# A change to a kernel

A Trainium2 kernel in raw Bass. Each change is traced through the code before it is run; then its result is given, and at the end why.

## The inputs

From the reference program:

~~~python
D_MODEL = 1024
BATCH = 1
SEQ = 256
DEPTH = 2
HEAD_DIM = 64
N_Q_HEADS = 8
N_KV_HEADS = 2
GQA_GROUP = N_Q_HEADS // N_KV_HEADS
ATTN_WIDTH = N_Q_HEADS * HEAD_DIM
KV_WIDTH = N_KV_HEADS * HEAD_DIM
QKV_COLS = ATTN_WIDTH + 2 * KV_WIDTH
CONV_WIDTH = D_MODEL - ATTN_WIDTH
IN_COLS = QKV_COLS + 3 * CONV_WIDTH
D_FF = 2752
BLOCK = 128
WINDOW = 128
N_BUCKETS = 32
MAX_DISTANCE = 128
GRID_W = 64
ROPE_THETA = 10000.0
SHORT_K = 3
HYENA_EMB = 33
HYENA_FILTER_WIDTH = 64
HYENA_MIN_DECAY = math.log(1e-2) / 0.3
HYENA_MAX_DECAY = math.log(1e-2) / 1.5
EPS = 1e-6
NEG_INF = -1e30
N_EVEN = (DEPTH + 1) // 2
N_ODD = DEPTH // 2
N_HEADS = D_MODEL // HEAD_DIM
A_HEADS = N_HEADS // 2
A_BRANCHES = ((128, 1), (512, 4), (2048, 16))
B_HEADS = N_HEADS - A_HEADS
B_Q_RANK = D_MODEL // 4
IDX_HEADS = 8
IDX_DIM = 32
TOPK_MAX = 256
C_HEADS = N_HEADS
C_KV_HEADS = C_HEADS // 8
C_WINDOW = 128
D_FF_2 = 2816
NUM_BUCKETS = 32
MAX_DISTANCE_2 = 2048
N_EVEN_2 = (DEPTH + 1) // 2
def setup_inputs(seed=0):
    out = dict(first_inputs(seed))
    for name, value in second_inputs(seed + 1).items():
        if name != "x":
            out[name + "_2"] = value
    return out
def setup_inputs(seed=0):
    import zlib
    import numpy as np
    out = dict(_drawn_inputs(seed))
    spreads = {}
    factors = {'rel_table': 2.869,
     'a_qk_g': 8.0,
     'a_sink': 8.0,
     'b_conv_b': 5.644,
     'c_qk_g': 8.0,
     'd_conv_b': 3.372,
     'd_f_b1': 3.349,
     'd_f_b2': 3.477,
     'd_f_b3': 3.146,
     'd_f_freq': 4.665,
     'final_g_2': 2.867,
     'hyb_cq_g_2': 4.24,
     'swa_sinks_2': 4.274}
    for name, (base, spread) in spreads.items():
        noise = np.random.default_rng([zlib.crc32(name.encode()), seed]).standard_normal(out[name].shape)
        drawn = base * np.exp(spread * noise) if base else spread * noise
        out[name] = __import__('jax').numpy.asarray(drawn.astype(out[name].dtype))
    for name, factor in factors.items():
        out[name] = (out[name] * factor).astype(out[name].dtype)
    return out
~~~

## The kernel

This version passes the check below. Parts that the changes do not touch are left out, as marked.

~~~python
import math
from contextlib import ExitStack
import numpy as np
import concourse.bass as bass
from concourse import mybir
F32 = mybir.dt.float32
BF16 = mybir.dt.bfloat16
ALU = mybir.AluOpType
ACT = mybir.ActivationFunctionType
AX = mybir.AxisListType
P = 128
D = 1024
KD = D // P
S = 256
TT = S // P
NFF = 22
FPAD = NFF * P
HD = 64
# ... lines 19 to 21 left out
SCALE = HD ** -0.5
# ... lines 23 to 26 left out
MODR = 4
AHEAD = 2
LAG = 2
# ... lines 30 to 47 left out
PAR_AT, PAR_W = offsets(PAR)
CST_AT, CST_W = offsets(CST)
CST0_AT, CST0_W = offsets(CST0)
STAGES = [("ffn", 66), ("ab", 26), ("ffn", 66), ("ffn", 66), ("cd", 26), ("ffn", 66),
          ("ffn", 66), ("hy", 33), ("ffn", 66), ("ffn", 66), ("sw", 18), ("ffn", 66)]
FIRST = []
# ... lines 54 to 60 left out
    cut = [len(blocks) * s // slots for s in range(slots + 1)]
    return [blocks[cut[s]:cut[s + 1]] for s in range(slots)]
MOD_AT = {0: [[]] + spread(2, 8, 20) + [[]], 2: [[]] + spread(8, 11, 20) + [[]],
# ... lines 64 to 66 left out
    if kind in ("ab", "cd"):
# ... lines 68 to 74 left out
MIXERS = {
    "ab": dict(chunks=18, values={5}, heads=attention_heads("ab")),
    "cd": dict(chunks=18, values={5}, heads=attention_heads("cd")),
    "hy": dict(chunks=23, values={8, 9, 10, 11, 18, 19, 20, 21},
# ... lines 79 to 84 stand in the diff
        def sb(name, shape, dt=F32):
            return ctx.enter_context(nc.sbuf_tensor(name, shape, dt))
        def sem(name):
            return ctx.enter_context(nc.semaphore(name))
# ... lines 89 to 91 left out
        modw = sb("modw", [P, MODR, D])
        condb = sb("condb", [P, D])
        macc = sb("macc", [P, 2, KD])
        ones = sb("ones", [P, P])
        x = sb("x", [P, KD, S])
        sq = sb("sq", [P, KD, S])
        proj = sb("proj", [P, 23, S])
# ... lines 99 to 105 left out
        biasT = sb("biasT", [P, 16, 384])
# ... lines 107 to 110 left out
        rs = sb("rs", [P, S])
        gu = sb("gu", [P, 2, 2, S])
        rsT = sb("rsT", [P, TT])
        rsI = sb("rsI", [P, TT])
        prob = sb("prob", [P, 2, TT, S])
        probT = sb("probT", [P, 2, TT * S])
        mx = sb("mx", [P, 2, TT])
        nbias = sb("nbias", [P, 2, TT])
        den = sb("den", [P, 2, TT])
# ... lines 120 to 132 stand in the diff
        zc = qb
        neg_sink = sb("neg_sink", [P, 24])
        spare = proj[:].rearrange("p c s -> p (c s)")
# ... lines 136 to 148 left out
        sqh = sq
# ... lines 150 to 153 left out
        acc = ctx.enter_context(nc.psum_tensor("acc", [P, 4 * 512], F32))
        pw = [ctx.enter_context(nc.psum_tensor(f"pw{i}", [P, 512], F32)) for i in range(LAG + 1)]
        pssq = ctx.enter_context(nc.psum_tensor("pssq", [P, 512], F32))
        def sink_col(i):
            o = PAR_AT["sinkA"][0]
            return par_s[:, o + i:o + i + 1]
        def pa(name, i=0, w=1, rows=P):
            o, _ = PAR_AT[name]
            return par_s[0:rows, o + i:o + i + w]
        def cs(name, i=0, w=None, rows=P):
            o, full = CST_AT[name]
            return cst_s[0:rows, o + i:o + i + (full if w is None else w)]
# ... lines 166 to 168 left out
        accv = acc[:].rearrange("p (k s) -> p k s", s=S)
        land_load = [sem(f"land_load{i}") for i in range(LAND)]
        hi_ready, lo_ready = sem("hi_ready"), sem("lo_ready")
        triple_used = sem("triple_used")
        mod_load = [sem(f"mod_load{i}") for i in range(MODR)]
        mod_used = sem("mod_used")
        cond_in = sem("cond_in")
        taps_out = sem("taps_out")
        sums_set = sem("sums_set")
        spectrum_ready = sem("spectrum_ready")
# ... lines 179 to 185 stand in the diff
        scaled, sum_ready, rsT_mm, rsT_ready = sem("scaled"), sem("sum_ready"), sem("rsT_mm"), sem("rsT_ready")
        sq_ready, ssq_ready = sem("sq_ready"), sem("ssq_ready")
        affine_ready, h_hi_ready, h_ready = sem("affine_ready"), sem("h_hi_ready"), sem("h_ready")
        gu_ready, silu_done, gated_ready = sem("gu_ready"), sem("silu_done"), sem("gated_ready")
        a_hi_ready, act_ready = sem("a_hi_ready"), sem("act_ready")
        x_updated, acc_done = sem("x_updated"), sem("acc_done")
        proj_mm, proj_evac = sem("proj_mm"), sem("proj_evac")
        mix_mm, mix_dve, mix_act = sem("mix_mm"), sem("mix_dve"), sem("mix_act")
        qk_ready, mask_ready = sem("qk_ready"), sem("mask_ready")
# ... lines 195 to 200 stand in the diff
        nf = np_ = nh = 0
        for i, (kind, _) in enumerate(STAGES):
            if kind == "ffn":
                ffn_no[i] = nf
                nf += 1
# ... lines 206 to 212 stand in the diff
        BIAS_IN = {"ab": 16, "hy": 48, "sw": 64}
        ROOT = {}
        for i, (kind, _) in enumerate(STAGES):
            ROOT["norm", i] = len(ROOT) + 1
            if kind == "cd":
# ... lines 218 to 223 left out
        def seen(kind, tt):
            return P if kind in ("hy", "sw") and tt == 0 else S
        block = ctx.enter_context(nc.Block())
        @block.sync
        def _(sp):
# ... lines 229 to 249 left out
            sp.dma_start(par_s[:, PAR_FIRST:PAR_W], par[:, PAR_FIRST:PAR_W]).then_inc(rest_in, 16)
            sp.dma_start(oh_s[0:33, :], cst0[0:33, 0:HOT]).then_inc(cst0_in, 16)
# ... lines 252 to 257 stand in the diff
                        load_triple(t, t % LAND)
                    if i == 0 and n == 1:
                        sp.dma_start(cst_s[:], cst).then_inc(cst_in, 16)
                    if i == 2 and n == 0:
                        sp.wait_ge(ssq_ready, 3)
                        sp.dma_start(late_s, cst0[:, HOT:CST0_W]).then_inc(decay_in, 16)
            sp.wait_ge(affine_ready, KD * (6 + 1))
            sp.dma_start(out, h).then_inc(out_saved, 16)
            sp.wait_ge(out_saved, 16)
        @block.gpsimd
# ... lines 268 to 275 stand in the diff
            pool.wait_ge(rows_saved, 64)
            for sets, before in (([(0, 0, 8)], None), ([(1, 0, 8), (2, 8, 8)], "cd"), ([(3, 0, 16)], "hy")):
                if before is not None:
                    pool.wait_ge(scores_ready, head_no[STAGE_OF[before]] + len(MIXERS[before]["heads"]))
                for which, at, count in sets:
                    pool.dma_start(biasT[:, at:at + count, :],
                                   bass.AP(scratch, which * 16 * 512, [[1, P], [512, count], [1, 384]])
                                   ).then_inc(bias_in, 16)
            pool.wait_ge(bias_in, 64)
        @block.tensor
        def _(pe):
            mm = nc.tensor.matmul
            def await_triple(t, blocks=3):
                pe.wait_ge(lo_ready, 3 * t + blocks)
            def product(o, lhs, rhs, start, stop):
                mm(o, lhs[0], rhs[0], start=start, stop=False, skip_group_check=True)
                mm(o, lhs[0], rhs[1], start=False, stop=False, skip_group_check=True)
                return mm(o, lhs[1], rhs[0], start=False, stop=stop, skip_group_check=True)
            def weights(t, b, i, j, n=P):
                return [r[:, t % RING, b, i * n + j.start:i * n + j.stop] for r in (ring_hi, ring_lo)]
            def hidden(k, j=slice(0, S)):
                return [h_hi[:, k, j], h_lo[:, k, j]]
# ... lines 298 to 327 left out
            def sumsq_of_sum(n):
                pe.wait_ge(sum_ready, n - 5)
                mm(pssq[:, 0:S], ones[:], sq[:, 0, :], start=True, stop=True).then_inc(ssq_ready, 1)
            def turn_root(n):
                pe.wait_ge(root_ready, ROOT["norm", n])
                for tt in range(TT):
                    m = mm(pssq[:, tt:tt + 1], rs[0:1, tt * P:(tt + 1) * P], ones[0:1, 0:1], start=(tt == 0), stop=True,
                           skip_group_check=True)
                m.then_inc(rsT_mm, 1)
# ... lines 337 to 427 left out
            def attention(i, kind):
# ... lines 429 to 465 left out
                def values(n):
                    qc, a, kc, vc, bias, masked, _, oc = heads[n]
# ... lines 468 to 472 left out
                    for kt in range(TT):
                        q0 = S - seen(kind, 0) if kt else 0
                        m = mm(acc[64 * a:64 * a + 64, o + q0:o + S], proj[:, vc, kt * P + 64 * a:kt * P + 64 * a + 64],
                               probT[:, g % 2, kt * S:(kt + 1) * S - q0], start=(kt == 0), stop=(kt == TT - 1),
                               skip_group_check=True)
# ... lines 478 to 485 left out
            def project_out(i, kind):
                lead = STAGES[i][1] - KD
                pe.wait_ge(o_evac, (head_no[i] + len(MIXERS[kind]["heads"])) // 2)
                for j in range(KD):
                    c = lead + j
                    t = FIRST[i] + c // 3
                    await_triple(t, c % 3 + 1)
                    for k in range(KD):
                        m = product(accv[:, j, :], weights(t, c % 3, k, slice(0, P)), hidden(k),
                                    start=(k == 0 and j % 2 == 0), stop=(k == KD - 1))
                        if k == 0 and j in (2, 4, 6):
# ... lines 497 to 502 stand in the diff
                if step == 2:
                    pe.wait_ge(spectrum_ready, 1)
# ... lines 505 to 511 stand in the diff
                pe.wait_ge(mix_dve, 4)
                for tt in range(TT):
                    for ct in range(4):
                        o = tt * 512 + ct * P
                        m = nc.tensor.transpose(acc[:, o:o + P], zc[:, ct, tt * P:(tt + 1) * P], cs("ident"))
# ... lines 517 to 520 left out
                for ct in range(4):
                    o = pw[ct // 2][:, (ct % 2) * S:(ct % 2 + 1) * S]
                    for n, (src, tab) in enumerate(((YR, "Ci"), (YN, "Si"))):
                        for jt in range(TT):
                            m = mm(o, src[:, jt, ct * P:(ct + 1) * P], cs(tab, jt * S, S),
                                   start=(n == jt == 0 and ct % 2 == 0), stop=(n == 1 and jt == TT - 1),
                                   skip_group_check=True)
                m.then_inc(mix_mm, 1)
            def indexer(i):
# ... lines 530 to 551 left out
                for r in range(4):
                    tt, hc = r // 2, r % 2
                    pe.wait_ge(mix_act, 2 + r)
                    for b in range(4):
# ... lines 556 to 562 stand in the diff
                    sumsq(i)
                if kind == "ffn":
                    ffn(i)
                    continue
# ... lines 567 to 577 stand in the diff
                    for c in range(5):
                        m = mm(accv[:, c, :], cs("rot"), proj[:, c, :], start=(c % 2 == 0), stop=True, skip_group_check=True)
# ... lines 580 to 584 left out
                project_out(i, kind)
            sumsq(NSTAGE)
# ... lines 587 to 593 stand in the diff
            def bias_rows():
                act.wait_ge(rest_in, 16)
                for which, n in enumerate((8, 8, 8, 16)):
                    act.wait_ge(filt_mm, which + 1)
                    fn(f_rows[0:n, which, :], acc[0:n, which * 512:(which + 1) * 512], ACT.Copy, scale=8.0).then_inc(rows_ready, 1)
            def filter_layer(l):
                act.wait_ge(filt_dve, l + 1)
                fn(fh(l), ft(0), ACT.Sin).then_inc(filt_act, 1)
# ... lines 602 to 607 left out
            def inverse_root(dst, src, scale, step):
                act.wait_ge(mix_mm, step)
                fn(dst, src, ACT.Ln, scale=scale, bias=eps_col[:, 0:1]).then_inc(ln_done, 1)
                inverse_roots.append(step)
                act.wait_ge(ln_done, len(inverse_roots))
                fn(dst, dst, ACT.Exp, scale=-0.5).then_inc(root_ready, 1)
# ... lines 614 to 616 left out
            def squares(n):
                for k in range(KD):
                    act.wait_ge(x_updated if n else x_in, KD * (n - 1) + k + 1 if n else 16)
                    fn(sq[:, k, :], x[:, k, :], ACT.Square).then_inc(sq_ready, 1)
            def norm_deferred(n):
                kind = STAGES[n][0]
                warm(ACT.Sqrt)
                late = STAGES[n - 1][0] == "ffn"
                if late:
# ... lines 626 to 632 stand in the diff
                        for q in (k - 1, k):
                            fn(sq[:, q, :], x[:, q, :], ACT.Square).then_inc(sq_ready, 1)
                if late:
                    split_high(AFTER[n - 1] - 1 + AHEAD, blocks=(2,))
                if kind == "ffn":
# ... lines 638 to 662 left out
            def split_high(t, blocks=range(3)):
                if t >= NT:
                    return
                act.wait_ge(land_load[t % LAND], 16 * (t // LAND + 1))
                if t >= RING:
                    act.wait_ge(triple_used, t - RING + 1)
                for b in blocks:
                    fn(ring_hi[:, t % RING, b, :], land[:, t % LAND, b, :], ACT.Copy).then_inc(hi_ready, 1)
            def silu(f, j):
                if deferred(i):
                    act.wait_ge(scaled, (f - 4) * NFF + j + 1)
                    fn(sig[:, j % 2, :], sig[:, j % 2, :], ACT.Silu).then_inc(silu_done, 1)
                else:
                    act.wait_ge(gu_ready, f * NFF + j + 1)
                    fn(sig[:, j % 2, :], pw[j % (LAG + 1)][:, 0:S], ACT.Silu).then_inc(silu_done, 1)
                act.wait_ge(gated_ready, f * NFF + j + 1)
                fn(a_hi[:, j % (LAG + 1), :], act_in[:, j % 2, :], ACT.Copy).then_inc(a_hi_ready, 1)
                if j < NFF - 1 and (j or not deferred(i)):
                    split_high(FIRST[i] + j + AHEAD)
# ... lines 682 to 693 stand in the diff
                        if i == 2 and j - 1 in LAYER_AT:
                            filter_layer(LAYER_AT.index(j - 1))
# ... lines 696 to 699 left out
                for c in range(MIXERS[kind]["chunks"]):
                    if c % 3 == 0:
                        split_high(FIRST[i] + c // 3 + AHEAD)
                    if kind == "cd" and c == 7:
                        root("filter", norm_c)
# ... lines 705 to 713 stand in the diff
                    inverse_root(rs[:], accv[:, 0, :], 1.0 / 256, 7)
                    act.wait_ge(mix_mm, 8)
                    fn(qb[:].rearrange("p c s -> p (c s)"), acc[:, 1024:2048], ACT.Copy)
                    fn(proj[:, 12:14, :].rearrange("p c s -> p (c s)"), acc[:, 0:512], ACT.Copy)
                    act.wait_ge(rsT_ready, 1)
# ... lines 719 to 728 left out
                heads = MIXERS[kind]["heads"]
                for n in range(len(heads) + 1):
                    g = head_no[i] + n
                    if n < len(heads):
# ... lines 733 to 736 left out
                        for tt in range(TT):
                            w = seen(kind, tt)
                            ins = fn(prob[:, g % 2, tt, 0:w], pw[g % 2][:, tt * S:tt * S + w], ACT.Exp, scale=SCALE,
                                     bias=nbias[:, g % 2, tt:tt + 1], accum_out=den[:, g % 2, tt:tt + 1])
# ... lines 741 to 754 left out
        def _(dve):
            v = nc.vector
            steps = [0]
            def done(ins):
                steps[0] += 1
                ins.then_inc(dve_step, 1)
                dve.wait_ge(dve_step, steps[0])
# ... lines 762 to 764 left out
            def reciprocal(dst, src, scale):
                done(v.tensor_scalar(dst, src, scale, EPS, ALU.mult, ALU.add))
                v.reciprocal(dst, dst).then_inc(recip_ready, 1)
            def sinks():
# ... lines 769 to 855 left out
            def norm(n):
# ... lines 857 to 872 left out
                for k in range(KD + 2):
# ... lines 874 to 876 left out
                    if k >= 2 and n < NSTAGE:
                        c = k - 2
                        dve.wait_ge(h_hi_ready, KD * n + c + 1)
                        if n < 6:
                            ins = v.scalar_tensor_tensor(h_lo[:, c, :], h[:, c, :], modT[:, 3 * n, c:c + 1], h_hi[:, c, :],
                                                         ALU.add, ALU.subtract)
                        else:
                            ins = v.tensor_tensor(h_lo[:, c, :], h[:, c, :], h_hi[:, c, :], ALU.subtract)
# ... lines 885 to 887 left out
            def split_low(t, blocks=range(3)):
                if t >= NT:
                    return
                for b in blocks:
                    dve.wait_ge(hi_ready, 3 * t + b + 1)
                    v.tensor_tensor(ring_lo[:, t % RING, b, :], land[:, t % LAND, b, :], ring_hi[:, t % RING, b, :],
                                    ALU.subtract).then_inc(lo_ready, 1)
            def split_output(c, n):
                done(v.tensor_copy(h_hi[:, c:c + n, :], sq[:, c:c + n, :]))
                done(v.tensor_tensor(h_lo[:, c:c + n, :], sq[:, c:c + n, :], h_hi[:, c:c + n, :], ALU.subtract))
# ... lines 898 to 922 left out
            def ffn(i):
# ... lines 924 to 951 left out
                gated(NFF - 1)
            def head_norms(i, kind, step):
# ... lines 954 to 962 stand in the diff
                for c in range(5):
                    v.tensor_tensor(sqh[:, c, :], accv[:, c, :], cs("sin"), ALU.mult)
                    ins = v.tensor_tensor(proj[:, c, :], proj[:, c, :], cs("cos"), ALU.mult)
                done(ins)
                v.tensor_tensor(proj[:, 0:5, :], proj[:, 0:5, :], sqh[:, 0:5, :], ALU.add).then_inc(qk_ready, 1)
            def short_conv(dst, src, w, b, n):
                for c in range(n):
                    ins = v.tensor_scalar(dst[:, c, :], src[:, c, :], pa(w, n + c), pa(b, c), ALU.mult, ALU.add)
                done(ins)
                for c in range(n):
                    ins = v.scalar_tensor_tensor(dst[:, c, 1:S], src[:, c, 0:S - 1], pa(w, c), dst[:, c, 1:S], ALU.mult, ALU.add)
                done(ins)
                for c in range(n):
# ... lines 976 to 987 stand in the diff
                v.tensor_tensor(zc[:], ucv[:, 4:8, :], ucv[:, 8:12, :], ALU.mult).then_inc(mix_dve, 1)
                dve.wait_ge(mix_mm, 5)
                UR = acc[:, 0:1024].rearrange("p (t c) -> p t c", t=TT)
                UI = acc[:, 1024:2048].rearrange("p (t c) -> p t c", t=TT)
# ... lines 992 to 998 left out
                for c in range(4):
                    ins = v.scalar_tensor_tensor(sq[:, 4 + c, :], zc[:, c, :], pa("skip", c),
# ... lines 1001 to 1005 left out
            def topk(i):
# ... lines 1007 to 1009 left out
                for k in range(2):
                    ins = v.scalar_tensor_tensor(sqh[:, k, :], proj[:, 12 + k, :], pa("hcq", k), rs[:], ALU.mult, ALU.mult)
# ... lines 1012 to 1015 left out
                for r in range(4):
                    tt, hc = r // 2, r % 2
                    dve.wait_ge(mix_act, 3 + r)
                    for b in range(4):
                        ins = v.scalar_tensor_tensor(msk[:, tt, :], relu[:, r % 2, b, :], widx[:, tt, 4 * hc + b:4 * hc + b + 1],
# ... lines 1021 to 1033 left out
            def attention(i, kind):
                heads = MIXERS[kind]["heads"]
# ... lines 1036 to 1061 left out
                for n in range(len(heads) + 3):
# ... lines 1063 to 1067 left out
                    if m >= 1 and m % 2 == 1 and m < len(heads):
                        g = head_no[i] + m
                        dve.wait_ge(pv_done, g + 1)
                        o = 1024 + (g // 2 % 2) * 512
# ... lines 1072 to 1077 stand in the diff
                    if (g, k) == (0, KD - 1):
                        dve.wait_ge(par_in, 16)
                    mod_block(g, k)
                    if (g, k) == (1, 3):
                        dve.wait_ge(ssq_ready, 1)
                        done(v.tensor_scalar(rs[:], pssq[:, 0:S], 1.0 / D, EPS, ALU.mult, ALU.add))
                        v.reciprocal(rs[:], rs[:]).then_inc(recip_ready, 1)
            for i, (kind, blocks) in enumerate(STAGES):
                norm(i)
                if kind == "ab":
                    sinks()
                if kind == "ffn":
# ... lines 1090 to 1095 stand in the diff
                        project_evac(i, kind)
                    for t in range(FIRST[i], FIRST[i] + (0 if deferred(i) else early)):
                        split_low(t + AHEAD)
# ... lines 1099 to 1107 stand in the diff
                        hyena(i)
                    if kind == "hy":
                        topk(i)
                    for t in range(FIRST[i] + early + AHEAD, AFTER[i]):
# ... lines 1112 to 1117 left out
def _constants():
# ... lines 1119 to 1159 left out
    seen = (d <= 128).astype(int) + (d % 4 == 0) + (d % 16 == 0)
    seen = np.where(rel > 0, 0, seen)
# ... lines 1162 to 1188 left out
        put(name, np.concatenate([a[src][0].T, a[src][0].T], axis=0))
# ... lines 1190 to 1207 left out
def _stream(a):
# ... lines 1209 to 1211 left out
    def tiles(w):
        n = w.shape[1] // P
        return w.reshape(KD, P, n, P).transpose(2, 1, 0, 3).reshape(n, P, D)
    def ffn(t, w1, w3, w2):
# ... lines 1216 to 1224 left out
    def heads(w, axis, n):
        shape = list(w.shape)
        shape[axis:axis + 1] = [n, HD]
        return np.take(w.reshape(shape), halves(n), axis=axis).reshape(w.shape)
    order = iter(((0, 0), (0, 1), (1, 0), (1, 1)))
    order2 = iter(((0, 0), (0, 1), (1, 0), (1, 1)))
    for i, (kind, _) in enumerate(STAGES):
        t = FIRST[i]
        if kind == "ffn":
            e = next(order if i < 6 else order2)
            s = "" if i < 6 else "_2"
            ffn(t, a["ffn_w1" + s][e], a["ffn_w3" + s][e], a["ffn_w2" + s][e])
            continue
# ... lines 1238 to 1244 stand in the diff
            aux = np.zeros((1, P, D), f)
            aux[0, :, 0:512] = a["hyb_wq_idx_2"][0].reshape(2, P, 256).transpose(1, 0, 2).reshape(P, 512)
            aux[0, :, 512:576] = w[:, 2848:2856].reshape(KD, P, 8).transpose(1, 0, 2).reshape(P, 64)
            parts = [tiles(np.concatenate([w[:, :2816]] + [w[:, 2816:2848]] * 4, axis=1)),
                     a["hyb_wq_b_2"][0].reshape(2, P, 512).transpose(1, 0, 2).reshape(1, P, D), aux,
# ... lines 1250 to 1256 stand in the diff
            flat[at:at + len(part)] = part
            at += len(part)
        assert at - 3 * t == STAGES[i][1]
# ... lines 1260 to 1278 left out
~~~

## The check

Each version is built for the chip and then run in the instruction-level simulator with its race detector on. The run must end, and the outputs must be finite and agree with the reference within bounds. A version can fail by a data race, a semaphore race, a deadlock, NaN or inf, wrong values, a read of memory that it has not written, or a refusal by the build. The simulator fills memory that was never written with NaN and refuses most reads of bytes that still belong to an earlier tile.

## Change 1, to the kernel above

~~~diff
--- before.py
+++ after.py
@@ -79,6 +79,14 @@
                heads=attention_heads("hyA") + attention_heads("hyB")),
     "sw": dict(chunks=10, values={9}, heads=attention_heads("sw")),
 }
+PAIRS = {
+    "ab": [(18 + c, 4, 5, (c, c + 4), (c, c + 4), c) for c in range(4)],
+    "sw": [(c, 8, 9, (c, c + 8), (8 + c, 16 + c), c) for c in range(8)],
+}
+CHUNKS = {
+    "ab": [0, 1, 2, 3, 4, 5] + [c + g for g in range(4) for c in (10, 14, 6)],
+    "sw": [8, 9] + list(range(8)),
+}
 def build(nc, stream, wmod, par, cst, cst0, xT, crow, out):
     scratch = nc.dram_tensor("bias_rows", (4, 16, 512), F32)
     with ExitStack() as ctx:
@@ -120,13 +128,20 @@
         esink = sb("esink", [P, 2, TT])
         KR = sb("KR", [P, TT, 512])
         KI = sb("KI", [P, TT, 512])
+        nb = sb("nb", [P, 2, 4])
+        dn = sb("dn", [P, 2, 4])
+        es = sb("es", [P, 2, 4])
         msk = sb("msk", [P, TT, S])
-        zeros = sb("zeros", [P, 512], BF16)
         top8 = sb("top8", [P, 2, 8])
         widx = sb("widx", [P, TT, 8])
         warmed = sb("warmed", [1, 1])
         eps_col = sb("eps_col", [P, 1])
         h = proj[:, 0:KD, :]
+        o_hi = modw[:].rearrange("p k n -> p (k n)")[:, 0:KD * P].bitcast(BF16).rearrange("p (k s) -> p k s", s=S)
+        o_lo = modw[:].rearrange("p k n -> p (k n)")[:, KD * P:2 * KD * P].bitcast(BF16).rearrange("p (k s) -> p k s", s=S)
+        pb = [prob[:], KR[:].rearrange("p t (a s) -> p t a s", a=2)]
+        def backwards(c):
+            return bass.AP(proj[:].tensor, proj[:, c, P - 1:P].offset, [[proj[:].ap[0][0], P], [P, TT], [-1, P]])
         oh_s = biasT[:].rearrange("p h c -> p (h c)")[:, 0:HOT]
         late_s = sq[:].rearrange("p k s -> p (k s)")[:, 0:CST0_W - HOT]
         wide = biasT[:].rearrange("p h c -> p (h c)")
@@ -179,7 +194,7 @@
         decay_in = sem("decay_in")
         mod_done = sem("mod_done")
         par_in, rest_in, cst_in, cst0_in, x_in = sem("par_in"), sem("rest_in"), sem("cst_in"), sem("cst0_in"), sem("x_in")
-        zeros_set = sem("zeros_set")
+        ones_set = sem("ones_set")
         cond_done = sem("cond_done")
         filt_mm, filt_dve, filt_act = sem("filt_mm"), sem("filt_dve"), sem("filt_act")
         rows_ready, rows_saved, bias_in = sem("rows_ready"), sem("rows_saved"), sem("bias_in")
@@ -195,6 +210,9 @@
         scores_ready, nb_ready, exp_done, p_ready = sem("scores_ready"), sem("nb_ready"), sem("exp_done"), sem("p_ready")
         pT_ready, ptb_ready, pv_done, o_evac = sem("pT_ready"), sem("ptb_ready"), sem("pv_done"), sem("o_evac")
         dve_step = sem("dve_step")
+        pair_s, pair_b, pair_e, pair_n = sem("pair_s"), sem("pair_b"), sem("pair_e"), sem("pair_n")
+        pair_t, pair_c, pair_v = sem("pair_t"), sem("pair_c"), sem("pair_v")
+        pair_oh, pair_o, conv_done = sem("pair_oh"), sem("pair_o"), sem("conv_done")
         recip_ready, root_ready, ln_done = sem("recip_ready"), sem("root_ready"), sem("ln_done")
         out_saved = sem("out_saved")
         ffn_no, proj_no, head_no = {}, {}, {}
@@ -206,7 +224,12 @@
             else:
                 proj_no[i], head_no[i] = np_, nh
                 np_ += MIXERS[kind]["chunks"]
-                nh += len(MIXERS[kind]["heads"])
+                nh += 0 if kind in PAIRS else len(MIXERS[kind]["heads"])
+        pair_no, n_pairs = {}, 0
+        for i, (kind, _) in enumerate(STAGES):
+            if kind in PAIRS:
+                pair_no[i] = n_pairs
+                n_pairs += len(PAIRS[kind])
         NSTAGE = len(STAGES)
         STAGE_OF = {kind: i for i, (kind, _) in enumerate(STAGES)}
         AFTER = [FIRST[i] + -(-blocks // 3) for i, (_, blocks) in enumerate(STAGES)]
@@ -252,6 +275,8 @@
             for i, (kind, blocks) in enumerate(STAGES):
                 mods = MOD_AT[i] if i in MOD_AT else []
                 for n, t in enumerate(range(FIRST[i] + AHEAD, AFTER[i] + AHEAD)):
+                    if n == 1 and i in MOD_AT and i and STAGES[i - 1][0] != "ffn":
+                        sp.wait_ge(triple_used, FIRST[i])
                     for g, k in mods[n] if n < len(mods) else []:
                         load_mod(g, k)
                     if t < NT:
@@ -268,8 +293,7 @@
         def _(pool):
             g = nc.gpsimd
             g.memset(eps_col[:], EPS)
-            g.memset(ones[:], 1.0)
-            g.memset(zeros[:], 0.0).then_inc(zeros_set, 1)
+            g.memset(ones[:], 1.0).then_inc(ones_set, 1)
             pool.wait_ge(rows_ready, 4)
             for which, n in enumerate((8, 8, 8, 16)):
                 pool.dma_start(scratch[which, 0:n, :], f_rows[0:n, which, :]).then_inc(rows_saved, 16)
@@ -497,6 +521,137 @@
                             m.then_inc(acc_done, 1)
                     if c % 3 == 2 or j == KD - 1:
                         m.then_inc(triple_used, 1)
+            def bank_of(kind, n):
+                if kind == "sw" and n < 6:
+                    return (pw[0][:], pw[1][:], acc[:, 0:512], acc[:, 512:1024], acc[:, 1024:1536], acc[:, 1536:2048])[n]
+                return (pw[0][:], pw[1][:])[n % 2]
+            def chunk(i, kind, n):
+                t, b = FIRST[i] + n // 3, n % 3
+                bank = bank_of(kind, n)
+                await_triple(t, b + 1)
+                if kind == "ab" and n >= 2:
+                    pe.wait_ge(proj_evac, proj_no[i] + n - 1)
+                if kind == "sw" and n >= 6:
+                    pe.wait_ge(proj_evac, proj_no[i] + (1, 6, 7, 8)[n - 6])
+                if CHUNKS[kind][n] in MIXERS[kind]["values"]:
+                    for tt in range(TT):
+                        for k in range(KD):
+                            m = product(bank[:, tt * P:(tt + 1) * P], hidden(k, slice(tt * P, (tt + 1) * P)),
+                                        weights(t, b, k, slice(0, P)), start=(tt == 0 and k == 0), stop=(k == KD - 1))
+                            if n and b == tt == k == 0:
+                                m.then_inc(triple_used, 1)
+                else:
+                    for k in range(KD):
+                        if n == 0:
+                            pe.wait_ge(h_ready, KD * i + k + 1)
+                        m = product(bank[:, 0:S], weights(t, b, k, slice(0, P)), hidden(k),
+                                    start=(k == 0), stop=(k == KD - 1))
+                        if n and b == k == 0:
+                            m.then_inc(triple_used, 1)
+                m.then_inc(proj_mm, 1)
+            def pair_scores(i, kind, p):
+                qc, kc, vc, bias, _, oc = PAIRS[kind][p]
+                g = pair_no[i] + p
+                if g:
+                    pe.wait_ge(pair_b, g)
+                for tt in range(TT):
+                    w = seen(kind, tt)
+                    for a in range(2):
+                        m = mm((pw[2], pssq)[a][:, tt * S:tt * S + w], proj[64 * a:64 * a + 64, qc, tt * P:(tt + 1) * P],
+                               proj[64 * a:64 * a + 64, kc, 0:w], start=(tt == 0), stop=True, skip_group_check=True)
+                m.then_inc(pair_s, 1)
+            def pair_turn(i, kind, p):
+                g = pair_no[i] + p
+                pe.wait_ge(pair_n, g + 1)
+                if g:
+                    pe.wait_ge(pair_c, g)
+                for a in range(2):
+                    for kt in range(TT):
+                        for tt in range(TT):
+                            if kt * P >= seen(kind, tt):
+                                continue
+                            o = a * 512 + kt * S + tt * P - (S - seen(kind, 0) if kt else 0)
+                            m = mm(acc[:, o:o + P], pb[g % 2][:, a, tt, kt * P:(kt + 1) * P], cs("anti"),
+                                   start=(kt == tt == 0), stop=True, skip_group_check=True)
+                m.then_inc(pair_t, 1)
+            def pair_values(i, kind, p):
+                qc, kc, vc, bias, _, oc = PAIRS[kind][p]
+                g = pair_no[i] + p
+                pe.wait_ge(pair_c, g + 1)
+                if g >= 2:
+                    pe.wait_ge(pair_o, g - 1)
+                o = 1024 + g % 2 * 512
+                for kt in range(TT):
+                    q0 = S - seen(kind, 0) if kt else 0
+                    for a in range(2):
+                        m = mm(acc[64 * a:64 * a + 64, o + q0:o + S], proj[:, vc, kt * P + 64 * a:kt * P + 64 * a + 64],
+                               probT[:, a, kt * S:(kt + 1) * S - q0], start=(kt == 0), stop=(kt == TT - 1),
+                               skip_group_check=True)
+                m.then_inc(pair_v, 1)
+            def merge(i, kind):
+                lead, last = STAGES[i][1] - KD, PAIRS[kind][-1][-1]
+                first = [k for k in range(KD) if k != last]
+                g = pair_no[i] + len(PAIRS[kind])
+                def out(j, ks):
+                    n = lead + j
+                    t, b = FIRST[i] + n // 3, n % 3
+                    await_triple(t, b + 1)
+                    for k in ks:
+                        m = product(accv[:, j, :], weights(t, b, k, slice(0, P)), [o_hi[:, k, :], o_lo[:, k, :]],
+                                    start=(k == first[0] and j % 2 == 0), stop=(k == last))
+                        if k == first[0] and j == 0 and lead % 3 == 0:
+                            m.then_inc(triple_used, 1)
+                        if k == first[0] and j in (2, 4, 6):
+                            m.then_inc(acc_done, 1)
+                    if last in ks and (b == 2 or j == KD - 1):
+                        m.then_inc(triple_used, 1)
+                pe.wait_ge(pair_o, g - 1)
+                if kind == "ab":
+                    pe.wait_ge(conv_done, 4)
+                out(0, first)
+                out(1, first)
+                pe.wait_ge(pair_o, g)
+                out(0, [last])
+                out(1, [last])
+                for j in range(2, KD):
+                    out(j, first + [last])
+            def mixer_sw(i):
+                for n in range(6):
+                    if n == 3:
+                        sumsq_of_sum(i)
+                    chunk(i, "sw", n)
+                turn_root(i)
+                pe.wait_ge(rsT_ready, 2)
+                pe.wait_ge(bias_in, 64)
+                for p in range(10):
+                    if p < 4:
+                        chunk(i, "sw", 6 + p)
+                    if p < 8:
+                        pe.wait_ge(proj_evac, proj_no[i] + (2, 3, 4, 5, 7, 8, 9, 10)[p])
+                        pair_scores(i, "sw", p)
+                    if p >= 2:
+                        pair_values(i, "sw", p - 2)
+                    if 1 <= p <= 8:
+                        pair_turn(i, "sw", p - 1)
+                merge(i, "sw")
+            def mixer_ab(i):
+                for n in range(7):
+                    chunk(i, "ab", n)
+                head_norms(1)
+                for n in range(7, 11):
+                    chunk(i, "ab", n)
+                pe.wait_ge(qk_ready, 1)
+                pe.wait_ge(bias_in, 16)
+                for p in range(6):
+                    if p < 4:
+                        pair_scores(i, "ab", p)
+                        for n in range(11 + 2 * p, min(13 + 2 * p, 18)):
+                            chunk(i, "ab", n)
+                    if p >= 2:
+                        pair_values(i, "ab", p - 2)
+                    if 1 <= p <= 4:
+                        pair_turn(i, "ab", p - 1)
+                merge(i, "ab")
             def head_norms(step):
                 if step == 1:
                     pe.wait_ge(rows_ready, 4)
@@ -505,7 +660,7 @@
                 pe.wait_ge(mix_dve, step)
                 for c in range(5):
                     m = mm(accv[:, c, :], cs("blk"), sqh[:, c, :], start=(c % 2 == 0), stop=True, skip_group_check=True)
-                    if c == 0:
+                    if c == 0 and step == 2:
                         m.then_inc(triple_used, 1)
                 m.then_inc(mix_mm, 1)
             def long_conv():
@@ -556,7 +711,7 @@
                         m = mm(acc[:, b * 512:b * 512 + S], proj[32 * b:32 * b + 32, 12 + hc, tt * P:(tt + 1) * P],
                                proj[32 * b:32 * b + 32, 22, :], start=True, stop=True)
                     m.then_inc(mix_mm, 1)
-            pe.wait_ge(zeros_set, 1)
+            pe.wait_ge(ones_set, 1)
             sumsq(0)
             for i, (kind, blocks) in enumerate(STAGES):
                 if i and not deferred(i):
@@ -567,11 +722,14 @@
                 if kind == "ab":
                     pe.wait_ge(cst_in, 16)
                     filter_start()
+                    mixer_ab(i)
+                    continue
+                if kind == "sw":
+                    mixer_sw(i)
+                    continue
                 if kind == "cd":
                     filter_spectrum()
                 project(i, kind)
-                if kind == "ab":
-                    head_norms(1)
                 if kind == "cd":
                     head_norms(2)
                     pe.wait_ge(mix_dve, 3)
@@ -587,7 +745,7 @@
         @block.scalar
         def _(act):
             fn = nc.scalar.activation
-            act.wait_ge(zeros_set, 1)
+            act.wait_ge(ones_set, 1)
             fn(warmed[:], ones[0:1, 0:1], ACT.Silu)
             act.wait_ge(cond_in, 16)
             fn(condb[:], condb[:], ACT.Silu).then_inc(cond_done, 1)
@@ -626,7 +784,7 @@
                     split_high(AFTER[n - 1] - 1 + AHEAD, blocks=(0, 1))
                 for k in range(KD):
                     act.wait_ge(x_updated, KD * (n - 1) + k + 1)
-                    if k == 0 and STAGES[n - 1][0] != "ffn":
+                    if k == 0 and STAGES[n - 1][0] not in PAIRS and STAGES[n - 1][0] != "ffn":
                         act.wait_ge(triple_used, AFTER[n - 1])
                     fn(h_hi[:, k, :], x[:, k, :], ACT.Copy, scale=pa("ng2", (n - 6) * KD + k)).then_inc(h_hi_ready, 1)
                     if k % 2:
@@ -682,12 +840,83 @@
             squares(0)
             root(("norm", 0), rs[:])
             split_high(0)
+            def pair_exp(i, kind, p):
+                sinks, g = PAIRS[kind][p][4], pair_no[i] + p
+                act.wait_ge(pair_b, g + 1)
+                for a in range(2):
+                    for tt in range(TT):
+                        q, w = 2 * a + tt, seen(kind, tt)
+                        fn(pb[g % 2][:, a, tt, 0:w], pb[g % 2][:, a, tt, 0:w], ACT.Exp, scale=-1.0, bias=nb[:, g % 2, q:q + 1],
+                           accum_out=dn[:, g % 2, q:q + 1])
+                for a in range(2):
+                    ins = fn(es[:, g % 2, 2 * a:2 * a + 2], nb[:, g % 2, 2 * a:2 * a + 2], ACT.Exp, bias=sink_col(sinks[a]))
+                ins.then_inc(pair_e, 1)
+            def pair_copy(i, kind, p):
+                g, w = pair_no[i] + p, seen(kind, 0) + S
+                act.wait_ge(pair_t, g + 1)
+                if g:
+                    act.wait_ge(pair_v, g)
+                for a in range(2):
+                    ins = fn(probT[:, a, 0:w], acc[:, a * 512:a * 512 + w], ACT.Copy)
+                ins.then_inc(pair_c, 1)
+            def pair_out(i, kind, p):
+                g, oc = pair_no[i] + p, PAIRS[kind][p][-1]
+                act.wait_ge(pair_v, g + 1)
+                o = 1024 + g % 2 * 512
+                fn(o_hi[:, oc, :], acc[:, o:o + S], ACT.Copy).then_inc(pair_oh, 1)
+            def mixer_sw(i):
+                t = FIRST[i] + 2
+                split_high(t)
+                split_high(t + 1)
+                for p in range(11):
+                    if p >= 3:
+                        pair_out(i, "sw", p - 3)
+                    if p < 8:
+                        pair_exp(i, "sw", p)
+                    if 1 <= p <= 8:
+                        pair_copy(i, "sw", p - 1)
+                    if p in (1, 3, 5):
+                        split_high(t + 2 + p // 2)
+                split_high(t + 5)
+            def mixer_ab(i):
+                t = FIRST[i] + 2
+                def evac(n):
+                    act.wait_ge(proj_mm, proj_no[i] + n + 1)
+                    fn(proj[:, CHUNKS["ab"][n], :], pw[n % 2][:, 0:S], ACT.Copy).then_inc(proj_evac, 1)
+                for n in range(7):
+                    if n % 3 == 0:
+                        split_high(t + n // 3)
+                    evac(n)
+                inverse_root(sqh[:, 0:5, :], accv[:, 0:5, :], 1.0 / HD, 1)
+                for n in range(7, 11):
+                    evac(n)
+                    if n == 9:
+                        split_high(t + 3)
+                for p in range(7):
+                    if p < 4:
+                        for n in range(11 + 2 * p, min(13 + 2 * p, 18)):
+                            evac(n)
+                    if p >= 3:
+                        pair_out(i, "ab", p - 3)
+                    if p < 4:
+                        pair_exp(i, "ab", p)
+                    if 1 <= p <= 4:
+                        pair_copy(i, "ab", p - 1)
+                    if p < 3:
+                        split_high(t + 4 + p)
+                split_high(t + 7)
+                split_high(t + 8)
             for i, (kind, blocks) in enumerate(STAGES):
                 norm(i)
                 if i == 0:
                     split_high(1)
                 if kind == "ab":
                     bias_rows()
+                    mixer_ab(i)
+                    continue
+                if kind == "sw":
+                    mixer_sw(i)
+                    continue
                 if kind == "ffn":
                     for j in range(NFF):
                         silu(ffn_no[i], j)
@@ -705,9 +934,8 @@
                     if not deferred(i):
                         act.wait_ge(proj_mm, proj_no[i] + c + 1)
                         fn(proj[:, c, :], pw[c % 2][:, 0:S], ACT.Copy).then_inc(proj_evac, 1)
-                if kind in ("ab", "cd"):
-                    inverse_root(sqh[:, 0:5, :], accv[:, 0:5, :], 1.0 / HD, 1 if kind == "ab" else 2)
                 if kind == "cd":
+                    inverse_root(sqh[:, 0:5, :], accv[:, 0:5, :], 1.0 / HD, 2)
                     act.wait_ge(mix_mm, 4)
                     fn(ztok.rearrange("p t c -> p (t c)"), acc[:, 0:1024], ACT.Copy).then_inc(mix_act, 1)
                 if kind == "hy":
@@ -954,9 +1182,16 @@
                 dve.wait_ge(proj_evac, proj_no[i] + 5)
                 v.tensor_tensor(sqh[:, 0:5, :], proj[:, 0:5, :], proj[:, 0:5, :], ALU.mult).then_inc(mix_dve, 1)
                 r = sqh[:, 0:5, :]
+                if kind == "ab":
+                    split_low(FIRST[i] + 3)
                 dve.wait_ge(root_ready, ROOT[kind])
                 g = "aqg" if kind == "ab" else "cqg"
-                v.scalar_tensor_tensor(proj[:, 0:4, :], proj[:, 0:4, :], pa(g, 0), r[:, 0:4, :], ALU.mult, ALU.mult)
+                if kind == "ab":
+                    for c in range(4):
+                        v.scalar_tensor_tensor(backwards(18 + c), proj[:, c, :].rearrange("p (t s) -> p t s", t=TT), pa(g, 0),
+                                               r[:, c, :].rearrange("p (t s) -> p t s", t=TT), ALU.mult, ALU.mult)
+                else:
+                    v.scalar_tensor_tensor(proj[:, 0:4, :], proj[:, 0:4, :], pa(g, 0), r[:, 0:4, :], ALU.mult, ALU.mult)
                 return v.scalar_tensor_tensor(proj[:, 4, :], proj[:, 4, :], pa(g, 1), r[:, 4, :], ALU.mult, ALU.mult)
             def rope():
                 dve.wait_ge(mix_mm, 3)
@@ -976,12 +1211,6 @@
                     ins = v.scalar_tensor_tensor(dst[:, c, 0:S - 1], src[:, c, 1:S], pa(w, 2 * n + c), dst[:, c, 0:S - 1],
                                                  ALU.mult, ALU.add)
                 done(ins)
-            def gated_conv(i):
-                dve.wait_ge(proj_evac, proj_no[i] + 18)
-                done(v.tensor_tensor(zc[:], proj[:, 10:14, :], proj[:, 14:18, :], ALU.mult))
-                short_conv(sq[:, 4:8, :], zc, "bcw", "bcb", 4)
-                done(v.tensor_tensor(sq[:, 4:8, :], sq[:, 4:8, :], proj[:, 6:10, :], ALU.mult))
-                split_output(4, 4)
             def hyena(i):
                 dve.wait_ge(proj_evac, proj_no[i] + 18)
                 short_conv(ucv, proj[:, 6:18, :], "dcw", "dcb", 12)
@@ -1072,6 +1301,101 @@
                         oc = heads[m][7]
                         done(v.tensor_copy(h_hi[:, oc, :], acc[:, o:o + S]))
                         v.tensor_tensor(h_lo[:, oc, :], acc[:, o:o + S], h_hi[:, oc, :], ALU.subtract).then_inc(o_evac, 1)
+            def pair_bias(i, kind, p):
+                bias, sinks, g = PAIRS[kind][p][3], PAIRS[kind][p][4], pair_no[i] + p
+                dve.wait_ge(pair_s, g + 1)
+                if g >= 2:
+                    dve.wait_ge(pair_t, g - 1)
+                for a in range(2):
+                    for tt in range(TT):
+                        q, w = 2 * a + tt, seen(kind, tt)
+                        ins = v.tensor_tensor_reduce(pb[g % 2][:, a, tt, 0:w], (pw[2], pssq)[a][:, tt * S:tt * S + w],
+                                                     biasT[:, bias[a], (1 - tt) * P:(1 - tt) * P + w], -SCALE,
+                                                     neg_sink[:, sinks[a]:sinks[a] + 1], ALU.add, ALU.min,
+                                                     nb[:, g % 2, q:q + 1])
+                ins.then_inc(pair_b, 1)
+            def pair_normal(i, kind, p):
+                g = pair_no[i] + p
+                dve.wait_ge(pair_e, g + 1)
+                done(v.tensor_tensor(dn[:, g % 2, :], dn[:, g % 2, :], es[:, g % 2, :], ALU.add))
+                done(v.reciprocal(dn[:, g % 2, :], dn[:, g % 2, :]))
+                for a in range(2):
+                    for tt in range(TT):
+                        q, w = 2 * a + tt, seen(kind, tt)
+                        ins = v.tensor_scalar(pb[g % 2][:, a, tt, 0:w], pb[g % 2][:, a, tt, 0:w], dn[:, g % 2, q:q + 1], None, ALU.mult)
+                ins.then_inc(pair_n, 1)
+            def pair_out(i, kind, p):
+                g, oc = pair_no[i] + p, PAIRS[kind][p][-1]
+                dve.wait_ge(pair_oh, g + 1)
+                o = 1024 + g % 2 * 512
+                v.tensor_tensor(o_lo[:, oc, :], acc[:, o:o + S], o_hi[:, oc, :], ALU.subtract).then_inc(pair_o, 1)
+            def mixer_sw(i):
+                t, n0 = FIRST[i] + 2, proj_no[i]
+                def evac(n):
+                    dve.wait_ge(proj_mm, n0 + n + 1)
+                    bank = (pw[0][:], pw[1][:], acc[:, 0:512], acc[:, 512:1024], acc[:, 1024:1536], acc[:, 1536:2048])[n] if n < 6 else pw[n % 2][:]
+                    c = CHUNKS["sw"][n]
+                    if n == 1:
+                        for tt in range(TT):
+                            ins = v.tensor_scalar(proj[:, c, tt * P:(tt + 1) * P], bank[:, tt * P:(tt + 1) * P], rsT[:, tt:tt + 1],
+                                                  None, ALU.mult)
+                    elif n == 0:
+                        ins = v.tensor_tensor(proj[:, c, :], bank[:, 0:S], rs[:], ALU.mult)
+                    else:
+                        ins = v.tensor_tensor(backwards(c), bank[:, 0:S].rearrange("p (t s) -> p t s", t=TT),
+                                              rs[:].rearrange("p (t s) -> p t s", t=TT), ALU.mult)
+                    ins.then_inc(proj_evac, 1)
+                evac(0)
+                evac(2)
+                split_low(t)
+                evac(3)
+                evac(4)
+                evac(5)
+                dve.wait_ge(rsT_mm, 2)
+                v.tensor_copy(rsT[:], pssq[:, 0:TT]).then_inc(rsT_ready, 1)
+                dve.wait_ge(rsT_ready, 2)
+                evac(1)
+                for p in range(11):
+                    if 1 <= p <= 8:
+                        pair_normal(i, "sw", p - 1)
+                    if p < 4:
+                        evac(6 + p)
+                    if p in (0, 2, 4, 6):
+                        split_low(t + 1 + p // 2)
+                    if p < 8:
+                        pair_bias(i, "sw", p)
+                    if p >= 3:
+                        pair_out(i, "sw", p - 3)
+                split_low(t + 5)
+            def gate_conv(i, c):
+                z, u = zc[:, c, :], sq[:, 4 + c, :]
+                dve.wait_ge(proj_evac, proj_no[i] + 9 + 3 * c)
+                done(v.tensor_tensor(z, proj[:, 10 + c, :], proj[:, 14 + c, :], ALU.mult))
+                done(v.tensor_scalar(u, z, pa("bcw", 4 + c), pa("bcb", c), ALU.mult, ALU.add))
+                done(v.scalar_tensor_tensor(u[:, 1:S], z[:, 0:S - 1], pa("bcw", c), u[:, 1:S], ALU.mult, ALU.add))
+                done(v.scalar_tensor_tensor(u[:, 0:S - 1], z[:, 1:S], pa("bcw", 8 + c), u[:, 0:S - 1], ALU.mult, ALU.add))
+                done(v.tensor_tensor(u, u, proj[:, 6 + c, :], ALU.mult))
+                done(v.tensor_copy(o_hi[:, 4 + c, :], u))
+                v.tensor_tensor(o_lo[:, 4 + c, :], u, o_hi[:, 4 + c, :], ALU.subtract).then_inc(conv_done, 1)
+            def mixer_ab(i):
+                t = FIRST[i] + 2
+                split_low(t)
+                head_norms(i, "ab", 1).then_inc(qk_ready, 1)
+                split_low(t + 2)
+                gate_conv(i, 0)
+                split_low(t + 3)
+                for p in range(7):
+                    if 1 <= p <= 4:
+                        pair_normal(i, "ab", p - 1)
+                    if p < 4:
+                        pair_bias(i, "ab", p)
+                    if p < 3:
+                        split_low(t + 4 + p)
+                        gate_conv(i, 1 + p)
+                    if p >= 3:
+                        pair_out(i, "ab", p - 3)
+                split_low(t + 7)
+                split_low(t + 8)
             dve.wait_ge(cond_done, 1)
             for g in range(MOD0):
                 for k in range(KD):
@@ -1090,6 +1414,10 @@
                     if i == 0:
                         split_low(1)
                     ffn(i)
+                elif kind == "sw":
+                    mixer_sw(i)
+                elif kind == "ab":
+                    mixer_ab(i)
                 else:
                     early = -(-MIXERS[kind]["chunks"] // 3)
                     if deferred(i):
@@ -1099,9 +1427,6 @@
                         if kind == "cd" and t == FIRST[i]:
                             filter_norm()
                             filter_spectrum()
-                    if kind == "ab":
-                        head_norms(i, kind, 1).then_inc(qk_ready, 1)
-                        gated_conv(i)
                     if kind == "cd":
                         head_norms(i, kind, 2).then_inc(mix_dve, 1)
                         rope()
@@ -1238,7 +1563,8 @@
         if kind in ("ab", "cd"):
             l = 0 if kind == "ab" else 1
             w, wo = a["w_in"][l], a["w_out"][l]
-            parts = [tiles(np.concatenate([heads(w[:, :512], 1, 8), w[:, 512:]], axis=1)),
+            cols = tiles(np.concatenate([heads(w[:, :512], 1, 8), w[:, 512:]], axis=1))
+            parts = [cols[CHUNKS[kind]] if kind in CHUNKS else cols,
                      tiles(np.concatenate([heads(wo[:512], 0, 8), wo[512:]], axis=0))]
         elif kind == "hy":
             w = a["hyb_w_in_2"][0]
@@ -1250,7 +1576,7 @@
                      tiles(a["hyb_w_out_2"][0])]
         else:
             w = a["swa_w_in_2"][0]
-            parts = [tiles(np.concatenate([heads(w[:, :1024], 1, 16), w[:, 1024:]], axis=1)),
+            parts = [tiles(np.concatenate([heads(w[:, :1024], 1, 16), w[:, 1024:]], axis=1))[CHUNKS["sw"]],
                      tiles(heads(a["swa_w_out_2"][0], 0, 16))]
         at = 3 * t
         for part in parts:
~~~

### Trace

1. Hunks in order.
 - Tables `PAIRS` and `CHUNKS` are added.
 - `zeros` is removed; `nb`, `dn`, `es` are added. `o_hi`/`o_lo` alias `modw`, `pb[1]` aliases `KR`, and `backwards(c)` is a reversed view of `proj`.
 - `zeros_set` becomes `ones_set`; ten semaphores are added; `nh` skips "ab" and "sw"; `pair_no` is added.
 - sync: `triple_used >= FIRST[i]` stands before some `load_mod`.
 - pe: `chunk`, `pair_scores`, `pair_turn`, `pair_values`, `merge`, `mixer_sw`, `mixer_ab`.
 - act and dve: matching mixers. Host: weight chunks are permuted.

2. Counts. `CHUNKS["ab"]` holds 6 + 12 = 18 entries: 0..5, 10,14,6, 11,15,7, 12,16,8, 13,17,9. `CHUNKS["sw"]` holds 10. Stage "ab" is 26 blocks, lead 18; "sw" is 18 blocks, lead 10. Both mixers keep `proj_no` growth at 18 and 10.

3. `triple_used` on "ab". In `chunk`, `n and b == 0` gives increments at n=3,6,9,12,15, five in all, each on the first product group and so covering the triple before it. In the value branch `b == tt == k == 0` is also met only for b=0; chunk 5 has n=5, b=2, so none comes from there. Merge has lead%3 = 0: j=0 with k=first[0] gives the sixth. Then n=20 (b=2), n=23 and n=25 give three. The total is 9 = ceil(26/3). For "sw": n=3,6,9 give three; lead%3 = 1, so n=11, 14, 17 give three; total 6. Both agree with `AFTER`.

4. Does the order of merge upset these? `out(0,first)`, `out(1,first)`, then `last`: `last in ks and b == 2`. For "sw", j=1 is n=11, b=2, and increments at `out(1,[last])`. n=9 lies in triple 3, with n=10 and n=11, so the count is placed after the last reader. Closed.

5. `last` for "ab" is 3, so `first` = [0,1,2,4,5,6,7]; start at k=0 and stop at k=3. For j≥2, `first + [last]` has the same order. At j=1, k=0, start is False, and j=0 started bank 0 earlier. The TensorE order is in program order, and the Trainium skill (PSUM page) says a clear bit means overwrite, so j=1 overwrites its columns. Correct.

6. Does the merge write `acc` over something unread? `accv[:,j]` for j=0,1 is bank 0, which held pair_turn output. The wait `pair_o >= g-1` implies pair_values g-2, and `pair_values` of the last pair waited on `pair_c >= g`, so ACT's copy is complete. Bank 1 (j=2,3) is the same. Banks 2 and 3 held pair outputs, and `pair_o >= g` precedes j=2. Closed.

7. PE/ACT lockstep on "ab". Projection chunk n waits for `proj_evac >= proj_no + n-1`, so two banks alternate. ACT evac n writes `proj[CHUNKS[n]]`. ACT order: evac 0..6, inverse_root, evac 7..10. PE: chunks 0..6, then `head_norms(1)`, which waits on `mix_dve >= 1`; DVE increments after `proj_evac >= 5`. CHUNKS 0..4 are q and k, so five suffice. Chunk 5 in a value branch writes token-major data; `fn(proj[:,5,:], pw[..][:,0:S])` keeps that form.

8. Splits on "ab". ACT highs are t (n=0), t+1 (n=3), t+2 (n=6), t+3 (n=9), with t=FIRST+2. DVE: does the low of t+1 exist? `split_low(t)`, then `head_norms` has `split_low(FIRST[i] + 3)` = t+1. Then t+2, t+3, t+4..t+6, t+7, t+8. FIRST comes from the preceding ffn and FIRST+1 from the norm after it. Nine lows. PE chunk 6 needs triple FIRST+2 and chunk 9 needs FIRST+3, which is lowered before the root wait. Chunk 12 needs FIRST+4 (t+2), and its ACT high is at n=6. DVE t+2 comes after head_norms, which waits on the root, which ACT computes after mix_mm, which PE gives after chunk 6. No cycle is visible.

9. Ring reuse: RING is in left-out lines. `split_high(t)` waits for `triple_used >= t-RING+1`. ACT at n=6 splits FIRST+4; with a ring of 3 that needs triple FIRST+1 used, which PE increments inside chunk 6. Chunk 6 waits on proj_evac of chunk 5, already issued by ACT; `evac(5)` precedes it. At n=9 the split of FIRST+5 follows evac(9), and needs triple_used from chunk 9. At p=0 the split of FIRST+6 needs triple FIRST+3, incremented at chunk 12, which is emitted at p=0. ACT has by then done evac(11), evac(12). At p=1, FIRST+7 needs chunk 15 (chunks 13,14 at p=1, chunk 15 at p=2).

10. Does step 9's p=1 point close a cycle? The wait needs `triple_used >= FIRST+7-RING+1`. With RING=3 that is FIRST+5, i.e. five triples used, given by chunk 15 at p=2. PE reaches chunk 15 after `pair_turn(0)`, which needs `pair_n >= 1`, and `pair_scores(2)`, which needs `pair_b >= 2`, and chunk 14's evac, which ACT gives before the split. DVE: `pair_bias(1)` needs pair_s 2, then `split_low(t+5)` follows it, waiting on the high, but after both items PE needs. 

11. A smaller ring would block here: ACT's p=2 split of FIRST+8 at RING=3 waits for FIRST+6, given only in merge. RING's value is left out. At RING=4 the p=2 wait is FIRST+5, met by chunk 15; in `mixer_sw` p=5 waits for FIRST+3, met by chunk 9. The verdict does not rest on the unseen number.

12. `gate_conv(c)` waits for `proj_evac` 9+3c: 9, 12, 15, 18. Conv chunks for c sit at n=6+3c..8+3c, exact. `gate_conv(3)`, at DVE p=2, needs chunk 17 at PE p=3. PE needs `pair_b >= 3`, issued before it by `pair_bias(2)`, and ACT's p=2 work needs `pair_n >= 2`, issued first too. It proceeds.

13. Orientation. `backwards(c)` starts at column 127 with steps [128,2],[-1,128], inside its chunk. Partition p of tile tt is then query 128tt+127-p; the Hankel bias `row[p + col]` with columns from (1-tt)*128 follows key minus query. `pb.T @ anti` restores query order. For "sw" kt=1,tt=1 lands at 256, and the copy width is 384. Right.

14. Softmax. Stored values are -(score+bias)*SCALE, the minimum seeded by -sink, then exp(-x+nb) and exp(nb+sink). Signs agree. The sw sinks reach index 23 of 24.

15. `pair_scores` puts the two row groups in different banks, `pw[2]` and `pssq`, both guarded by `pair_b`. In `pair_values` the two halves share a bank in separate quadrants, so each start clears only its own bits. `turn_root`'s use of `pssq` ends at `rsT_ready >= 2`.

16. Buffer reuse: `pb[g%2]` waits for `pair_t >= g-1`; `probT` waits for `pair_v >= g`; output banks wait for `pair_o >= g-1`. `dn` of pair g-2 is read before `pair_bias(g)` is issued. `done` separates the reciprocal steps.

17. `modw` alias: KD*P = 1024 words give 2048 bf16 = 8*256. Later mod loads wait for `triple_used >= FIRST[i]`, after merge's last matmul. Mod blocks of stage 0 are consumed on DVE earlier. `KR` is first filled at "cd", after pair 3, and "sw" follows "hy".

18. sw evacuation: DVE order 0,2,3,4,5,1 matches thresholds (1,6,7,8) and (2,3,4,5,7,8,9,10). `evac(0)` reads `rs`, whose root wait would sit in the left-out part of `norm`; that cannot be settled here. Pool sets: `bias_in` 16 and 64 still match, and `scores_ready` counts start at "cd" with `head_no` 0.

19. The counts, banks and reversals agree and no printed line breaks. The riskiest new access is `o_hi`/`o_lo` in `modw`, closed by `sp.wait_ge(triple_used, FIRST[i])`. The residual risks are the unseen `rs` wait and the ring depth. The forecast is that the version passes.

Verdict before the run: it passes the check (chance of passing: 72 in 100).

### Result

The version passed the check. It also gave the right result on a Trainium2 chip.

## Why change 1 passed

A near version deadlocked:

~~~text
DeadlockException: Deadlock detected!
simulate(): machine quiescent with 28 timeline(s) still parked — deadlock:
  core 0 I-18642: parked on SemWait { wait: SyncWait { sync_type: semaphore, id: 143, ant_name: Some("x_updated"), wait_mode: sem_ge_imm, wait_value: Some(15), wait_reg: None }, receive_overhead_ns: 8 }
  core 0 I-21505: parked on SemWait { wait: SyncWait { sync_type: semaphore, id: 104, ant_name: Some("triple_used"), wait_mode: sem_ge_imm, wait_value: Some(31), wait_reg: None }, receive_overhead_ns: 7 }
[cut]
~~~

From that version to this one:

~~~diff
--- before.py
+++ after.py
@@ -600,4 +600,6 @@
                         m = product(accv[:, j, :], weights(t, b, k, slice(0, P)), [o_hi[:, k, :], o_lo[:, k, :]],
                                     start=(k == first[0] and j % 2 == 0), stop=(k == last))
+                        if k == first[0] and j == 0 and lead % 3 == 0:
+                            m.then_inc(triple_used, 1)
                         if k == first[0] and j in (2, 4, 6):
                             m.then_inc(acc_done, 1)
~~~

The easiest place to break is the count of `triple_used`. The change narrows the old increment in `head_norms` to `if c == 0 and step == 2:`, so "ab" loses its credit for the last projection triple. `chunk` gives five credits (n = 3, 6, 9, 12, 15). Blocks 15, 16 and 17 form a sixth triple, and no chunk 18 follows to credit it. In `merge`, `if k == first[0] and j == 0 and lead % 3 == 0:` supplies that credit, since lead is 18. Blocks 20, 23 and 25 give three more, nine in all. "sw" has lead 10, needs no such credit and reaches six without it.

The near version differs only by lacking those two lines. Stage 0 gives 22 and "ab" then gives 8, which stops at 30. `FIRST[2]` is 22 + 9 = 31, the value named in the parked `triple_used` wait. The new `sp.wait_ge(triple_used, FIRST[i])` asks for that value. The left-out update of `x` may ask for it too: `merge` raises `acc_done` only at j = 2, 4, 6, and `x_updated` 15 is the seventh block of this stage. The message does not name the engines, so this pairing is likely. The rule, that a wait needs its full count of increments, comes from the code and the message.

The trace in hindsight. The forecast was right. Step 3 decided it: it finds the sixth credit in `merge` and totals nine for "ab" and six for "sw".

Step 9, "Chunk 6 waits on proj_evac of chunk 5": false; the count is 5, chunks 0 to 4. Step 10, "chunk 14's evac": false; chunk 15 waits for count 14, chunks 0 to 13. Step 11, "The verdict does not rest on the unseen number": false; its own RING=3 case blocks, because DVE needs that split before `gate_conv(3)` and `merge` waits for `conv_done` 4.

Step 17's first fill of `KR` and step 18's `rs` wait rested on left-out lines. The pass settles ring depth and both of these doubts for this version.

To carry over. When a rewrite moves a semaphore's per-triple increments between helpers, recount the total for every stage kind, above all the triple that ends exactly where one loop hands over to the next, and compare it with the cumulative values that later waits ask for.
